# A change to a kernel

A Trainium2 kernel in raw Bass. Each change is traced through the code before it is run; then its result is given, and at the end why.

## The inputs

From the reference program:

~~~python
D_MODEL = 1024
BATCH = 1
SEQ = 512
DEPTH = 1
CTX_LEN = 256
GRID_W = 64
D_MIX = D_MODEL
D_ATTN = D_MIX // 2
D_CONV = D_MIX - D_ATTN
HEAD_DIM = 64
N_Q_HEADS = D_ATTN // HEAD_DIM
N_KV_HEADS = 2
GROUP = N_Q_HEADS // N_KV_HEADS
ROPE_AXIS_DIM = HEAD_DIM // 2
ROPE_THETA = 10000.0
Q_BLOCK = 128
CONV_WIDTH = 31
CONV_PAD = (CONV_WIDTH - 1) // 2
EPS = 1e-6
Q_LO, Q_HI = 0, D_ATTN
K_LO, K_HI = Q_HI, Q_HI + N_KV_HEADS * HEAD_DIM
V_LO, V_HI = K_HI, K_HI + N_KV_HEADS * HEAD_DIM
ZA_LO, ZA_HI = V_HI, V_HI + D_ATTN
GLU_LO, GLU_HI = ZA_HI, ZA_HI + 2 * D_CONV
ZC_LO, ZC_HI = GLU_HI, GLU_HI + D_CONV
D_IN = ZC_HI
N_MIXERS = 2
MIX_WIDTH = 3 * D_MODEL // 4
MEM_WIDTH = D_MODEL - MIX_WIDTH
MEM_HEADS = 4
MEM_HEAD_DIM = MEM_WIDTH // MEM_HEADS
MEM_TOKENS = 256
RWKV_HEADS = MIX_WIDTH // HEAD_DIM
DECAY_LORA = 64
ICLR_LORA = 64
GATE_LORA = 128
RWKV_COLS = 3 * MIX_WIDTH + DECAY_LORA + ICLR_LORA + GATE_LORA
RWKV_IN = RWKV_COLS + MEM_WIDTH
D_FF = 4 * D_MODEL
def setup_inputs(seed=0):
    out = dict(first_inputs(seed))
    for name, value in second_inputs(seed + 1).items():
        if name != "x":
            out[name + "_2"] = value
    return out
def setup_inputs(seed=0):
    import zlib
    import numpy as np
    out = dict(_drawn_inputs(seed))
    spreads = {}
    factors = {'ctx': 3.117,
     'b_mod': 2.964,
     'q_norm_w': 8.0,
     'k_norm_w': 8.0,
     'conv_b': 7.034,
     'conv_ln_w': 3.613,
     'conv_ln_b': 8.0,
     'b_pw': 5.864,
     'mem_norm_g_2': 8.0,
     'mem_q_norm_g_2': 8.0,
     'mem_k_norm_g_2': 8.0,
     'rw_w2_2': 4.837,
     'rw_a0_2': 3.578,
     'rw_k_k_2': 11.239,
     'rw_lnx_g_2': 11.696,
     'rw_lnx_b_2': 55.264,
     'norm_ffn_g_2': 3.637,
     'rw_r_k_2': 3.107}
    for name, (base, spread) in spreads.items():
        noise = np.random.default_rng([zlib.crc32(name.encode()), seed]).standard_normal(out[name].shape)
        drawn = base * np.exp(spread * noise) if base else spread * noise
        out[name] = jnp.asarray(drawn.astype(out[name].dtype))
    for name, factor in factors.items():
        out[name] = (out[name] * factor).astype(out[name].dtype)
    return out
~~~

## The kernel

This version passes the check below. Parts that the changes do not touch are left out, as marked.

~~~python
from contextlib import ExitStack
import numpy as np
import concourse.bass as bass
from concourse import mybir
F32 = mybir.dt.float32
F32R = mybir.dt.float32r
ALU = mybir.AluOpType
ACT = mybir.ActivationFunctionType
AX = mybir.AxisListType.X
P = 128
D = 1024
DK = D // P
S = 512
SC = 256
SM = 256
DH = 64
NQ = 4
CK = 4
TAPS = 31
PAD = (TAPS - 1) // 2
SKEYS = SC + S
KT = SKEYS // P
MT = SM // P
NP = 6
C = 64
NC = S // C
G = 4
NG = NC // G
LEVELS = (2, 4, 8, 16, 32)
FF = 4096 // P
HALVES = 2
FH_TILES = FF // HALVES
DOWN_BLOCKS = FH_TILES // DK
GRID_W = 64
EPS = 1e-6
GN_EPS = 64e-5
DECAY = float(np.exp(-0.5))
KK_LEAST = 1e-24
KK_SCALE = 2.0 ** 16
SIG_MOST = 1e18
RING = 6
SBUF_AT, SBUF_WORDS = 4128, 57344
UNITS = NQ * 2 * (S // P)
MUNITS = 2 * 2 * (S // P)
# ... lines 45 to 50 stand in the diff
VEC = [("norm_w", 8), ("b_shift", 8), ("b_scale", 8), ("b_gate", 8), ("qn", 1), ("kn", 1),
       ("conv_b", 4), ("ln_w", 4), ("ln_b", 4), ("b_pw", 4), ("conv_w", 4 * TAPS), ("mu", 20),
       ("w0", 6), ("a0", 6), ("k_k", 6), ("k_a", 6), ("r_k", 6), ("lnx_g", 6), ("lnx_b", 6),
       ("g_mix", 8), ("g_ffn", 8), ("g_mem", 8), ("mqn", 1), ("mkn", 1), ("cc", 16)]
AT = {}
_n = 0
for _k, _w in VEC:
    AT[_k] = _n
    _n += _w
NVEC = _n
LORA_AT, G2_AT = NVEC, NVEC + 768
NSMALL = NVEC + 2 * 768
MU_WDAD, MU_GD, MU_PAIR = 0, 1, 2
TAB = [("cos", S), ("sin", S), ("reset", S), ("rot", P), ("heads", P), ("ones", P), ("ident", P),
       ("before", P), ("upto", P), ("m1", P)] + [(f"m{b}", P) for b in LEVELS]
TAT = {}
_n = 0
for _k, _w in TAB:
    TAT[_k] = (_n, _w)
    _n += _w
NTAB = _n
BLOCKS = (["kmem0", "kmem1"]
          + [f"shift{k}" for k in range(DK)] + [f"scale{k}" for k in range(DK)] + ["vmem0", "vmem1"]
          + [f"{x}{i}" for i in range(CK) for x in "ag"]
          + ["k", "v"] + [f"q{j}" for j in range(NQ)] + [f"zc{i}" for i in range(CK)]
          + [f"za{j}" for j in range(NQ)] + [f"gate{k}" for k in range(DK)] + ["pw0", "pw1"]
          + [f"out{m}" for m in range(DK)]
          + ["wdad", "gd"] + [f"{x}_{p}" for p in range(NP) for x in "krv"] + ["qm0", "qm1"]
          + [f"mix{m}" for m in range(DK)]
          + [n for h in range(HALVES)
             for n in ([f"up{m}" for m in range(h * FH_TILES, (h + 1) * FH_TILES)]
                       + [f"down{h}_{m}_{b}" for m in range(DK) for b in range(DOWN_BLOCKS)])])
BLOCK_AT = {n: i for i, n in enumerate(BLOCKS)}
IN_BLOCKS = BLOCKS[BLOCK_AT["a0"]:BLOCK_AT["gate0"]]
SPLIT = IN_BLOCKS + [n for n in BLOCKS if n.startswith(("out", "mix", "up", "down"))]
SPLIT_AT = {n: i for i, n in enumerate(SPLIT)}
OUT_ORDER = (4, 5, 6, 7, 0, 1, 2, 3)
CAT_ORDER = (0, 1, 2, 3, 4, 6, 7, 5)
BESIDE_CHAIN = [[("k", 0, 2)], [("k", 2, 4)], [("k", 4, 6)], [("k", 6, DK)], [("r", 0, 1)], [("r", 1, 4)],
                [("r", 4, DK)]]
assert len(BESIDE_CHAIN) == NC - 1 and MU_CHAIN + NC - 1 + 3 == MUNITS + MAHEAD + 1
def beside_chain(p, x):
    return f"{x}_{p + 2}" if p + 2 < NP else {"k": "qm0", "r": "qm1"}[x]
def beside_level(p, b):
    last = {LEVELS[0]: ["gm"], LEVELS[1]: ["gv"], LEVELS[3]: ["gg"]}.get(b, []) if p else []
    following = {LEVELS[1]: ["v"], LEVELS[3]: ["bon"]}.get(b, []) if p + 1 < NP else []
    return [f"{x}_{p - 1}" for x in last] + [f"{x}_{p + 1}" for x in following]
QZ_BLOCKS = [f"q{j}" for j in range(NQ)] + [f"zc{i}" for i in range(CK)] + [f"za{j}" for j in range(NQ)]
def psum_order():
    o = [(n, 1, None) for n in ("mem_sum", "ctx_sum", "kmem0", "kmem1", "hs0", "hs1")]
    rotation = [None]
    def add(*names):
# ... lines 103 to 107 left out
    for n, x in enumerate(QZ_BLOCKS):
# ... lines 109 to 111 left out
        elif n <= NQ:
# ... lines 113 to 115 left out
    for i in range(UNITS + AHEAD + 1):
        if i < UNITS:
            o.append((f"s{i}", 2, pair % 3 * 2))
            pair += 1
        if 0 <= i - AHEAD < UNITS:
            o.append((f"pt{i - AHEAD}", 2, pair % 3 * 2))
# ... lines 122 to 124 left out
        v = i - AHEAD - 1
# ... lines 126 to 137 left out
    for p in range(NP):
# ... lines 139 to 166 left out
        elif not final:
# ... lines 168 to 176 left out
def psum_plan():
    last, count, at, plan = [None] * 8, [0] * 8, 0, {}
    for name, n, pinned in psum_order():
        here = at % 8 if pinned is None else at % 8 % 7 if pinned == ROTATE_7 else pinned
        count[here] += 1
        before = []
        for b in range(here, here + n):
            if last[b] is not None and last[b] not in before:
                before.append(last[b])
            last[b] = name
        assert name not in plan, name
        plan[name] = (here, n, count[here], before)
        at = here + n
    return plan
def last_product(block):
    for g in ("shift", "scale", "gate"):
# ... lines 193 to 196 left out
def build(nc, small, tables, xT, ctxT, memT, weights, outT):
    plan = psum_plan()
    with ExitStack() as ctx:
        room = [SBUF_AT]
        placed = {}
        def sb(name, *shape):
            words = int(np.prod(shape[1:]))
            placed[name] = room[0]
            t = nc.alloc_sbuf_tensor_at(name, list(shape), F32, offset=4 * room[0])
# ... lines 206 to 208 left out
        def over(name, base, at, *shape):
            return nc.alloc_sbuf_tensor_at(name, list(shape), F32R, offset=4 * (placed[base] + at))
        def sem(name):
            return ctx.enter_context(nc.semaphore(name))
# ... lines 213 to 229 left out
        SMALLT = sb("small_temps", P, 256)
# ... lines 231 to 246 left out
        PR = region(8 * S, AHEAD + 1, SKEYS)
        PT = region(8 * S + (AHEAD + 1) * SKEYS, 2, SKEYS)
# ... lines 249 to 273 left out
        MPR = region(inputs + 4 * S, MAHEAD + 1, SM)
        MPT = region(inputs + 6 * S, 2, SM)
        CATH = over("mixed_high", "work", 0, P, DK, S)
        CATL = over("mixed_low", "work", half, P, DK, S)
        SQ2 = region(inputs, DK, S)
        WH = [over("in_weights_high", "work", 0, P, 2, D)]
        WL = [over("in_weights_low", "work", DK * S, P, 2, D)]
        WH.append(over("out_weights_high", "work", 0, P, 2, D))
        WL.append(over("out_weights_low", "work", 16 * S, P, 2, D))
        WH.append(over("weights_high", "work", 2 * FH_TILES * S, P, 2, D))
        WL.append(over("weights_low", "work", 2 * FH_TILES * S + 2 * D, P, 2, D))
        OUTH = over("gated_high", "normed", 0, P, DK, S)
        OUTL = over("gated_low", "work", DK * S, P, DK, S)
        SQ1 = QZ.rearrange("p a b c -> p (a b) c")
        FS = region(0, FH_TILES, S)
        FL = over("hidden_low", "work", 0, P, FH_TILES, S)
        FH = over("hidden_high", "work", FH_TILES * S, P, FH_TILES, S)
        UH = over("normed_high", "mixed", 0, P, DK, S)
        UL = over("normed_low", "normed", 0, P, DK, S)
        assert half + DK * S <= 2 * FH_TILES * S and 2 * FH_TILES * S + 4 * D <= WORKW
        def col(name, i=0, rows=slice(0, P)):
            return SV[rows, AT[name] + i:AT[name] + i + 1]
        def cols(name, i, n):
            return SV[:, AT[name] + i:AT[name] + i + n]
        def tab(name):
            return TB[:, TAT[name][0]:TAT[name][0] + TAT[name][1]]
        def tab4(name):
            return tab(name)[:, None, :].to_broadcast([P, G, P])
        NEG = SMALLT[:, 0:12]
        KA1 = SMALLT[:, 12:18]
        MU1 = SMALLT[:, 18:38]
        SILU_C = SMALLT[:, 38:54].rearrange("p (k w) -> p k w", k=DK)
        SILU_E = SMALLT[:, 54:70]
        ROWMAX, NEGMAX, ROWSUM, ROWINV = (SMALLT[:, 72 + 4 * i:76 + 4 * i] for i in range(4))
        ELC = [SMALLT[:, 96 + i * NC:96 + (i + 1) * NC] for i in range(2)]
        full = [sem(f"psum_full{b}") for b in range(8)]
        free = [sem(f"psum_free{b}") for b in range(8)]
        slot = [sem(f"slot_loaded{i}") for i in range(RING)]
        tables_in, small_in, mem_in, x_in, ctx_in = map(
            sem, ("tables_in", "small_in", "mem_in", "x_in", "ctx_in"))
        token_tables_in = sem("token_tables_in")
        mod_block_used = sem("mod_block_used")
        squares, rstd, normed = sem("squares_ready"), sem("rstd_ready"), sem("normed_ready")
        res_squares = sem("residual_squares_ready")
        c_exp, c_den, c_sig, c_ready = map(sem, ("c_exp", "c_den", "c_sigmoid", "c_silu_ready"))
        mod_ready = sem("modulation_ready")
        consts_ready = sem("derived_columns_ready")
        sig_exp, sig_den, sig_out = map(sem, ("sigmoid_exp", "sigmoid_denominator", "sigmoid_ready"))
        head_sq, head_rs = sem("head_squares_ready"), sem("head_rstd_ready")
        q_ready, k_ready = sem("q_ready"), sem("k_ready")
        zeroed = sem("zeroed")
        negmax, probs_scaled, pt_used = sem("negmax_ready"), sem("probs_scaled"), sem("row_sums")
# ... lines 326 to 332 stand in the diff
        bd_ready, v_ready = sem("a_b_blocks_ready"), sem("v_blocks_ready")
        k_blocks, r_ready, key_step, gn_done = map(sem, ("k_blocks_ready", "r_blocks_ready", "key_step", "gn_done"))
        x_first = sem("inverse_started")
        gn_sq, gn_rs = sem("gn_squares"), sem("gn_rstd")
        w_high, w_low, half_used = map(sem, ("weights_high_ready", "weights_low_ready", "first_down_block_used"))
        cat_high, cat_low = sem("mixed_high_ready"), sem("mixed_low_ready")
        out_high, out_low = sem("gated_high_ready"), sem("gated_low_ready")
        u_high, u_low = sem("normed_high_ready"), sem("normed_low_ready")
        h_relu, h_high, h_low = map(sem, ("hidden_relu", "hidden_high_ready", "hidden_low_ready"))
        out_stored = sem("out_stored")
        act_step, vec_step = sem("act_step"), sem("vec_step")
        def bank(name, w=None, rows=slice(0, P)):
            b, n, _, _ = plan[name]
            return psum[rows, b * S:b * S + (w or n * S)]
        def bank4(name):
            return bank(name).rearrange("p (g t) -> p g t", g=G)
        def is_full(name):
            return full[plan[name][0]], plan[name][2]
        def is_free(name):
            return free[plan[name][0]], plan[name][2]
        def group(q):
            return 0 if q < SPLIT_AT["out0"] else 1 if q < SPLIT_AT["mix0"] else 2
        def split_used(q):
            name = SPLIT[q]
            if not name.startswith("down"):
                return is_full({"k": "kx", "v": "vx"}.get(name, name))
            product, b = name.rsplit("_", 1)
            if int(b) == DOWN_BLOCKS - 1:
# ... lines 361 to 366 stand in the diff
            ins.then_inc(free[plan[name][0]], 1)
        sigmoids = ([(f"g{i}", True, is_free(f"a{i}")) for i in range(CK)]
                    + [(f"zc{i}", False, is_free(f"zc{i}")) for i in range(CK)]
                    + [(f"za{j}", False, is_free(f"za{j}")) for j in range(NQ)]
                    + [(f"conv{i}", False, (conv_act, i + 1)) for i in range(CK)]
                    + [("wd", False, (low_used, 1)), ("gd_sig", False, None)]
                    + [(f"{x}_{p}", True, None) for p in range(NP) for x in "wA"])
        sig_at, kept = {}, 0
        for n, (name, frees, _) in enumerate(sigmoids):
            kept += not frees
            sig_at[name] = (n, is_free(name) if frees else (sig_exp, kept))
        heads = ([("kmem0", is_free("kmem0")), ("kmem1", is_free("kmem1")), ("kx", (k_ready, 1)),
                  ("kc", is_free("kc"))] + [(f"q{j}", (q_ready, j + 1)) for j in range(NQ)]
                 + [("qm0", is_free("qm0")), ("qm1", is_free("qm1"))])
        head_at = {name: n for n, (name, _) in enumerate(heads)}
        block = ctx.enter_context(nc.Block())
        @block.sync
        def _(sp):
            sp.dma_start(MEM, memT).then_inc(mem_in, 16)
            sp.dma_start(TB[:, 3 * S:], tables[:, 3 * S:]).then_inc(tables_in, 16)
            sp.dma_start(SV[:], small).then_inc(small_in, 16)
            sp.dma_start(CTX, ctxT).then_inc(ctx_in, 16)
            mod_seen = 0
            for b, name in enumerate(BLOCKS):
                if b == BLOCK_AT["shift4"]:
                    sp.dma_start(X[:], xT).then_inc(x_in, 16)
                if b == BLOCK_AT["scale4"]:
                    sp.dma_start(TB[:, 0:3 * S], tables[:, 0:3 * S]).then_inc(token_tables_in, 16)
                if b >= RING:
                    before = last_product(BLOCKS[b - RING])
                    if before in SPLIT_AT and BLOCKS[b - RING] not in ("k", "v"):
                        sp.wait_ge(w_low, SPLIT_AT[before] + 1)
                    elif before is None:
                        mod_seen += 1
                        sp.wait_ge(mod_block_used, mod_seen)
                    else:
                        sp.wait_ge(*is_full(before))
                sp.dma_start(ring[:, b % RING, :], weights[b]).then_inc(slot[b % RING], 16)
            for m in range(DK):
                sp.wait_ge(*is_free(f"down{HALVES - 1}_{m}"))
                sp.dma_start(outT[:, m, :], X[:, m, :]).then_inc(out_stored, 16)
            sp.wait_ge(out_stored, 16 * DK)
        @block.gpsimd
        def _(pool):
            pool.memset(GLU, 0.0).then_inc(zeroed, 1)
            pool.memset(QZ, 0.0).then_inc(zeroed, 1)
            pool.wait_ge(*is_free(f"out{DK - 1}"))
            pool.memset(TZ, 0.0).then_inc(zeroed, 1)
            pool.wait_ge(*is_full("h1_sum"))
            for z in (ABD, BBD, KBD, RBD[0], VBD, H[0][:, 0, :]):
                pool.memset(z, 0.0).then_inc(zeroed, 1)
# ... lines 418 to 436 left out
        def _(pe):
            order = iter(psum_order())
            def take(name, w=None, rows=slice(0, P)):
                assert next(order)[0] == name, name
                for before in plan[name][3]:
                    pe.wait_ge(*is_free(before))
# ... lines 443 to 516 left out
            modulation("scale")
            modulation_turn("shift", MODROW[0])
            modulation_turn("scale", MODROW[1])
# ... lines 520 to 540 left out
            out = take("v_lo", SC)
            for t in range(SC // P):
                for k in range(DK):
                    last = pe.matmul(out[:, t * P:(t + 1) * P], CTX[:, k, t * P:(t + 1) * P],
                                     wt[:, k * P:(k + 1) * P], start=k == 0, stop=k == DK - 1)
            full_inc(last, "v_lo")
            for n, x in enumerate(QZ_BLOCKS):
                in_product(x, x)
                if n == 0:
                    pe.wait_ge(*is_free("vx"))
                    out = take("v_hi")
                    for t in range(S // P):
                        last = pe.transpose(out[:, t * P:(t + 1) * P], RS[:, 0, t * P:(t + 1) * P], tab("ident"))
                    full_inc(last, "v_hi")
                elif n <= NQ:
                    head_sums(3 + n)
                    rotate(n, f"q{n - 1}")
            def turn(name, tiles, src):
                out = take(name, tiles * P)
                for t in range(tiles):
                    last = pe.transpose(out[:, t * P:(t + 1) * P], src[:, t * P:(t + 1) * P], tab("ident"))
                full_inc(last, name)
            def beside_attention(i):
                name = BESIDE_ATTENTION.get(i)
                if name == "gate_t":
                    modulation_turn("gate", MODROW[0])
                if name == "cmean":
                    pe.wait_ge(conv_out, CK)
                    sum_over("cmean", lambda k: CV[:, k, :], CK, S)
                if name == "cvar":
                    pe.wait_ge(conv_sq, 1)
                    sum_over("cvar", lambda k: SQ[:, k, :], CK, S)
                if name in [f"pw{n}" for n in range(CK)]:
                    n = int(name[2])
                    pe.wait_ge(conv_act, CK)
                    wt = loaded(f"pw{n // 2}")
                    out = take(name)
                    for k in range(CK):
                        at = (n % 2 * CK + k) * P
                        last = pe.matmul(out, wt[:, at:at + P], CV[:, k, :], start=k == 0, stop=k == CK - 1)
                    full_inc(last, name)
            modulation("gate")
            pe.wait_ge(k_ready, 1)
            pe.wait_ge(*is_free("kc"))
            pe.wait_ge(*is_free("v_hi"))
            for i in range(UNITS + AHEAD + 1):
                if i < UNITS:
                    j, h, qt = i // 8, i // 4 % 2, i % 4
                    pe.wait_ge(q_ready, j + 1)
                    s = take(f"s{i}")
                    q = QZ[:, h, j, qt * P:(qt + 1) * P]
                    pe.matmul(s[:, 0:S], q, KTT[:, 0:S], start=True, stop=True)
# ... lines 593 to 599 stand in the diff
                if v >= 0:
                    j, h, qt = v // 8, v // 4 % 2, v % 4
                    if v % 8 == 0:
                        o = take(f"o{j}")
                    pe.wait_ge(*is_free(f"pt{v}"))
                    for t in range(KT):
                        last = pe.matmul(o[h * DH:(h + 1) * DH, qt * P:(qt + 1) * P],
                                         VT[:, t, h * DH:(h + 1) * DH],
                                         PT[:, v % 2, t * P:(t + 1) * P], start=t == 0, stop=t == KT - 1)
                    if v % 8 == 7:
                        full_inc(last, f"o{j}")
            def gated_tile(n, k):
                pe.wait_ge(out_low, n + 1)
            for m in range(DK):
                full_inc(split_product(f"out{m}", take(f"out{m}"), lambda k: OUTH[:, k, :], lambda k: OUTL[:, k, :],
                                       order=OUT_ORDER, each=gated_tile if m == 0 else None), f"out{m}")
            sum_over("h1_sum", lambda k: SQ1[:, k, :], DK, S, each=(res_squares, 1))
            project("wdad", "wdad", lambda k: U[:, k, :], each=(normed, 3 + DK))
            project("gd", "gd", lambda k: U[:, k, :])
            def memory_unit(i):
                if i < MUNITS:
                    j, h, qt = i // 8, i // 4 % 2, i % 4
                    pe.wait_ge(*is_free(f"qm{j}"))
# ... lines 623 to 629 stand in the diff
                    j, h, qt = v // 8, v // 4 % 2, v % 4
                    if v % 8 == 0:
                        outs["mo"] = take(f"mo{j}")
                    pe.wait_ge(*is_free(f"et{v}"))
                    for t in range(MT):
                        last = pe.matmul(outs["mo"][h * DH:(h + 1) * DH, qt * P:(qt + 1) * P],
                                         VMEM[:, t, (2 * j + h) * DH:(2 * j + h + 1) * DH],
                                         MPT[:, v % 2, t * P:(t + 1) * P], start=t == 0, stop=t == MT - 1)
                    if v % 8 == 7:
                        full_inc(last, f"mo{j}")
            outs = {}
            def project_part(name, lo, hi):
                x = name[0]
                wt = loaded(name)
                if lo == 0:
                    outs[x] = take(name)
                for k in range(lo, hi):
                    last = pe.matmul(outs[x], wt[:, k * P:(k + 1) * P], U[:, k, :], start=k == 0, stop=k == DK - 1)
                if hi == DK:
                    full_inc(last, name)
            def low_rank(p):
                pe.wait_ge(low_used, 1)
                for x, src in (("w", TZ[:, 0, :]), ("A", TZ[:, 1, :])):
                    one(f"{x}_{p}", SV[:, LORA_AT + p * P:LORA_AT + (p + 1) * P], src)
            def kk_sum(p):
                pe.wait_ge(kk_sq, p + 1)
                one(f"kks_{p}", tab("heads"), HS[:, 0, :])
            def bonus_sum(p):
                pe.wait_ge(bonus_in, p + 1)
                one(f"bon_{p}", tab("heads"), T2)
            def gn_mean(p):
                pe.wait_ge(*is_free(f"y_{p}_{NG - 1}"))
                one(f"gm_{p}", tab("heads"), CAT[:, p, :])
            def gn_square(p):
                pe.wait_ge(gn_sq, p + 1)
                one(f"gv_{p}", tab("heads"), HS[:, 1, :])
            def gate_low_rank(p):
                pe.wait_ge(sig_out, sig_at["gd_sig"][0] + 1)
                one(f"gg_{p}", SV[:, G2_AT + p * P:G2_AT + (p + 1) * P], SGD)
            def four(name, *terms):
                out = take(name).rearrange("p (g t) -> p g t", g=G)
                for c in range(G):
                    for n, (stationary, moving) in enumerate(terms):
                        last = pe.matmul(out[:, c, :], stationary[:, c, :], moving[:, c, :],
                                         start=n == 0, stop=n == len(terms) - 1)
                full_inc(last, name)
            def turn4(name, src):
                out = take(name).rearrange("p (g t) -> p g t", g=G)
                for c in range(G):
                    last = pe.transpose(out[:, c, :], src[:, c, :], tab("ident"))
                full_inc(last, name)
# ... lines 681 to 690 left out
            for p in range(NP):
# ... lines 692 to 706 left out
                for b in LEVELS:
# ... lines 708 to 724 left out
                    if p == NP - 1:
                        memory_unit(2 * LEVELS.index(b))
# ... lines 727 to 735 left out
                    if p == NP - 1:
                        memory_unit(2 * LEVELS.index(b) + 1)
# ... lines 738 to 788 left out
                elif p + 1 < NP:
# ... lines 790 to 817 left out
        def _(act):
# ... lines 819 to 823 left out
            def rms(name, out, w, scale, eps, done):
                act.wait_ge(*is_full(name))
                free_inc(act.activation(out, bank(name, w), ACT.Ln, bias=eps, scale=scale), name)
                act.wait_ge(*is_free(name))
                act.activation(out, out, ACT.Exp, scale=-0.5).then_inc(done, 1)
            def sigmoid(name, src, out=None, bias=0.0, scale=-1.0, rows=slice(0, P)):
# ... lines 830 to 833 left out
                act.activation(e, src, ACT.Exp, bias=bias, scale=scale).then_inc(exp_done[0], 1)
                act.wait_ge(sig_den, n + 1)
                link(act.activation(e, e, ACT.Ln))
                act.activation(e if out is None else out, e, ACT.Exp, scale=-1.0).then_inc(sig_out, 1)
# ... lines 838 to 840 left out
            def head_squares(name, w=S, weight=None, rot_before=None):
# ... lines 842 to 844 left out
                if weight is not None:
                    if rot_before is not None:
                        act.wait_ge(*is_free(rot_before))
                    free_inc(act.activation(QW[:, 0:w], bank(name, w), ACT.Copy, scale=weight), name)
# ... lines 849 to 853 left out
            def copy_out(name, out, w=None, before=None):
# ... lines 855 to 862 left out
            act.activation(SILU_E, cols("cc", 0, 2 * DK), ACT.Exp, scale=-1.0).then_inc(c_exp, 1)
# ... lines 864 to 867 left out
            act.activation(SILU_E, SILU_E, ACT.Exp, scale=-1.0).then_inc(c_sig, 1)
# ... lines 869 to 880 left out
            rms("x_sum", RS[:, 0, :], S, 1.0 / D, EPS, rstd)
            modulation_rows("scale", MODROW[1])
            def weights_high(q):
                first = q < 2 or group(q) != group(q - 2)
                if not first:
                    act.wait_ge(*split_used(q - 2))
                elif group(q) == 0:
                    act.wait_ge(*is_full("x_sum"))
                elif group(q) == 1:
                    act.wait_ge(*is_full("cvar"))
                else:
                    act.wait_ge(*is_full(f"y_{NP - 1}_{NG - 1}"))
                b = BLOCK_AT[SPLIT[q]]
                act.wait_ge(slot[b % RING], 16 * (b // RING + 1))
                act.activation(WH[group(q)][:, q % 2, :], ring[:, b % RING, :], ACT.Copy).then_inc(w_high, 1)
            weights_high(0)
            weights_high(1)
            for k in range(DK):
                act.wait_ge(normed, 2 + k)
                act.activation(UH[:, k, :], U[:, k, :], ACT.Copy).then_inc(u_high, 1)
            copy_out("vmem", VMEM.rearrange("p a b -> p (a b)"))
            for n, x in enumerate(IN_BLOCKS):
                if n + 2 < len(IN_BLOCKS):
                    weights_high(n + 2)
                if x[0] == "g":
                    act.wait_ge(*is_full(x))
                    sigmoid(x, bank(x))
                if x == "k":
                    head_norm("kx", weight=col("kn"))
                    head_norm("kc", SC)
                if x == "v":
                    copy_out("vx", RS[:, 0, :])
                    flat = VT.rearrange("p a b -> p (a b)")
                    copy_out("v_lo", flat[:, 0:SC], SC)
                if x == "q0":
                    copy_out("v_hi", flat[:, SC:SKEYS], S)
                if x[0] == "q":
                    head_squares(x, weight=col("qn"), rot_before=f"rot{x[1]}")
                if n > SPLIT_AT["q0"] and n <= SPLIT_AT["q0"] + NQ:
                    head_rstd(IN_BLOCKS[n - 1])
                if x[0] == "z":
                    act.wait_ge(*is_full(x))
                    sigmoid(x, bank(x))
            def exp_scores(i, base, s_name, t_name, probs, n, w):
                act.wait_ge(negmax, base + i + 1)
                if i >= n:
                    act.wait_ge(*is_full(f"{t_name}{i - n}"))
                free_inc(act.activation(probs[:, i % n, :], bank(f"{s_name}{i}", w), ACT.Exp,
                                        bias=NEGMAX[:, i % 4:i % 4 + 1], scale=DH ** -0.5,
                                        accum_out=ROWSUM[:, i % 4:i % 4 + 1]), f"{s_name}{i}")
            act.wait_ge(q_ready, NQ)
            modulation_rows("gate", MODROW[0])
# ... lines 933 to 942 stand in the diff
                    act.wait_ge(*is_free("cmean"))
                    act.activation(SQ[:, 0:CK, :], CV, ACT.Square).then_inc(conv_sq, 1)
                if i == 16:
                    rms("cvar", RS[:, 1, :], S, 1.0 / (CK * P), EPS, conv_rs)
                if 18 <= i < 18 + CK:
                    act.wait_ge(conv_ln, i - 17)
                    sigmoid(f"conv{i - 18}", CV[:, i - 18, :])
            weights_high(SPLIT_AT["out0"])
            weights_high(SPLIT_AT["out0"] + 1)
            for k in OUT_ORDER:
                act.wait_ge(*is_free(f"o{k}" if k < NQ else f"pw{k - NQ}"))
                act.activation(OUTH[:, k, :], CAT[:, k, :], ACT.Copy).then_inc(out_high, 1)
            for m in range(DK):
                if m + 2 < DK:
                    weights_high(SPLIT_AT["out0"] + m + 2)
                act.wait_ge(*is_free(f"out{m}"))
                act.activation(SQ1[:, m, :], X[:, m, :], ACT.Square).then_inc(res_squares, 1)
            rms("h1_sum", RS[:, 0, :], S, 1.0 / D, EPS, rstd)
            def shift_start(name, n, out):
                act.wait_ge(*is_full(name))
                act.activation(out, bank(name), ACT.Copy, scale=MU1[:, n:n + 1]).then_inc(partial, 1)
            act.wait_ge(consts_ready, 1)
            shift_start("wdad", MU_WDAD, T1)
            shift_start("gd", MU_GD, T2)
            act.wait_ge(*is_free("wdad"))
            sigmoid("wd", T1[0:DH, :], scale=-2.0, rows=slice(0, DH))
            act.wait_ge(*is_free("gd"))
            sigmoid("gd_sig", T2, out=SGD)
            def memory_unit(i):
                if i < MUNITS:
                    exp_scores(i, UNITS, "e", "et", MPR, MAHEAD + 1, SM)
                if 0 <= i - MAHEAD < MUNITS:
                    copy_out(f"et{i - MAHEAD}", MPT[:, (i - MAHEAD) % 2, :], SM)
            def pair_inputs(p):
                if p:
                    act.wait_ge(bd_ready, p)
                    act.wait_ge(r_ready, p)
                for i, (x, out) in enumerate((("w", EL), ("A", AV))):
                    act.wait_ge(*is_full(f"{x}_{p}"))
                    sigmoid(f"{x}_{p}", bank(f"{x}_{p}"), out=out, bias=NEG[:, i * NP + p:i * NP + p + 1])
                shift_start(f"k_{p}", MU_PAIR + 3 * p, K0)
                act.wait_ge(scan_done, p + 1)
                act.activation(T1, T1, ACT.Exp, scale=-DECAY)
                link(act.activation(EL, LG, ACT.Exp, scale=-DECAY))
                act.activation(LG, LG, ACT.Exp, scale=DECAY).then_inc(exps_done, 1)
                act.wait_ge(*is_free(f"k_{p}"))
                if p:
                    act.wait_ge(*is_full(f"kks_{p - 1}"))
                act.activation(HS[:, 0, :], K0, ACT.Square, scale=col("k_k", p)).then_inc(kk_sq, 1)
                shift_start(f"r_{p}", MU_PAIR + 3 * p + 1, R0)
                act.wait_ge(*is_free(f"kks_{p}"))
                link(act.activation(HR[:, 0, :], HR[:, 0, :], ACT.Ln, scale=KK_SCALE))
                act.activation(HR[:, 0, :], HR[:, 0, :], ACT.Exp, scale=-0.5,
# ... lines 996 to 1016 left out
            for p in range(NP):
# ... lines 1018 to 1020 left out
                for b in LEVELS:
                    for g in range(NG):
                        copy_out(f"xt{b}_{p}_{g}", XT[g])
                    if p == NP - 1:
                        memory_unit(2 * LEVELS.index(b))
                        memory_unit(2 * LEVELS.index(b) + 1)
# ... lines 1027 to 1037 left out
                elif p + 1 < NP:
# ... lines 1039 to 1081 left out
        def _(vec):
# ... lines 1083 to 1129 left out
            modulation_columns("scale", 1, "b_scale")
# ... lines 1131 to 1161 left out
            def convolve(i, lo, hi):
                vec.wait_ge(*is_free(f"a{i}"))
                sums = (CV[:, i, :], CT)
                for t in range(lo, hi):
# ... lines 1166 to 1173 left out
                    elif t == 1:
# ... lines 1175 to 1192 left out
                rotary(1 + j, 4 + j)
                vec.tensor_tensor(QZ[0:DH, 0, j, :], T1[0:DH, :], HR[0:DH, j % 2, :], ALU.mult)
                vec.tensor_tensor(QZ[DH:P, 1, j, :], T1[DH:P, :], HR[DH:P, j % 2, :], ALU.mult).then_inc(q_ready, 1)
            taps = 0
            for n, x in enumerate(IN_BLOCKS):
                if n + 2 < len(IN_BLOCKS):
                    weights_low(n + 2)
                if x[0] == "g":
                    glu(int(x[1]))
                if x == "k":
                    vec.wait_ge(token_tables_in, 16)
                    vec.wait_ge(*is_free("kx"))
                    rotary(0, 2)
                    vec.tensor_tensor(KTT[:, SC:SKEYS], T1, HR[:, 0, :], ALU.mult).then_inc(k_ready, 1)
                    vec.wait_ge(head_rs, 4)
                    free_inc(scaled_product(KTT[:, 0:SC], bank("kc", SC), col("kn"), HR[:, 1, 0:SC]), "kc")
                    vec.wait_ge(zeroed, 2)
                if n > SPLIT_AT["q0"] and n <= SPLIT_AT["q0"] + NQ:
                    queries(int(IN_BLOCKS[n - 1][1]))
                if x[0] == "z":
                    denominator(x)
                    s = sigmoid_of(x)
                    out = ZC if x[1] == "c" else ZA
                    free_inc(vec.tensor_tensor(out[:, int(x[2]), :], bank(x), s, ALU.mult), x)
                more = min(IN_TAPS[n], CK * TAPS - taps)
                while more:
                    lo = taps % TAPS
                    hi = min(lo + more, TAPS)
                    convolve(taps // TAPS, lo, hi)
                    taps += hi - lo
                    more -= hi - lo
            convolve(2, taps - 2 * TAPS, TAPS)
            def row_max(i, s_name, w):
                vec.wait_ge(*is_full(f"{s_name}{i}"))
                one = slice(i % 4, i % 4 + 1)
                link(vec.tensor_reduce(ROWMAX[:, one], bank(f"{s_name}{i}", w), AX, ALU.max))
                vec.tensor_scalar(NEGMAX[:, one], ROWMAX[:, one], -DH ** -0.5, None, ALU.mult).then_inc(negmax, 1)
            def divide(i, s_name, probs, n):
                vec.wait_ge(*is_free(f"{s_name}{i}"))
                one = slice(i % 4, i % 4 + 1)
                link(vec.reciprocal(ROWINV[:, one], ROWSUM[:, one]))
                vec.tensor_scalar(probs[:, i % n, :], probs[:, i % n, :], ROWINV[:, one], None,
                                  ALU.mult).then_inc(probs_scaled, 1)
            def gated_heads(j):
                vec.wait_ge(*is_full(f"o{j}"))
                free_inc(vec.tensor_tensor(CAT[:, j, :], bank(f"o{j}"), ZA[:, j, :], ALU.mult), f"o{j}")
            vec.wait_ge(*is_free("za3"))
            for i in range(UNITS + 1):
                if 24 <= i < 24 + CK:
                    n = i - 24
                    vec.wait_ge(*is_full(f"pw{n}"))
                    free_inc(scaled_product(CAT[:, NQ + n, :], bank(f"pw{n}"), col("b_pw", n), ZC[:, n, :], ALU.add),
# ... lines 1245 to 1254 stand in the diff
                    convolve(3, 3 * i, min(3 * i + 3, TAPS))
                if i == 4:
                    modulation_columns("gate", 2, "b_gate")
                if 13 <= i < 15:
                    vec.wait_ge(*is_full("cmean"))
                    for n in range(2 * (i - 13), 2 * (i - 12)):
                        ins = scaled_sum(CV[:, n, :], bank("cmean"), -1.0 / (CK * P), CV[:, n, :])
                    if i == 14:
                        free_inc(ins, "cmean")
                if 17 <= i < 17 + CK:
                    n = i - 17
                    vec.wait_ge(conv_rs, 1)
                    link(scaled_product(CV[:, n, :], CV[:, n, :], col("ln_w", n), RS[:, 1, :]))
                    vec.tensor_scalar(CV[:, n, :], CV[:, n, :], col("ln_b", n), None, ALU.add).then_inc(conv_ln, 1)
                if 19 <= i < 19 + CK:
                    n = i - 19
                    denominator(f"conv{n}")
                    s = sigmoid_of(f"conv{n}")
                    vec.tensor_tensor(CV[:, n, :], CV[:, n, :], s, ALU.mult).then_inc(conv_act, 1)
            gated_heads(NQ - 1)
            vec.wait_ge(conv_out, CK)
            weights_low(SPLIT_AT["out0"])
            for n, k in enumerate(OUT_ORDER):
                vec.wait_ge(out_high, n + 1)
                vec.tensor_tensor(OUTL[:, k, :], CAT[:, k, :], OUTH[:, k, :].bitcast(F32), ALU.subtract
                                  ).then_inc(out_low, 1)
            weights_low(SPLIT_AT["out0"] + 1)
            vec.wait_ge(*is_free("gate_t"))
            for m in range(DK):
                if m + 2 < DK:
                    weights_low(SPLIT_AT["out0"] + m + 2)
                vec.wait_ge(*is_full(f"out{m}"))
                free_inc(scaled_sum(X[:, m, :], bank(f"out{m}"), MOD[:, 2, m, 0:1], X[:, m, :]), f"out{m}")
            def normalise(n, row, gain, behind=None):
                vec.wait_ge(rstd, n)
                for k in range(DK + 1):
                    if k < DK:
                        scaled_product(U[:, k, :], X[:, k, :], col(gain, k), RS[:, row, :]).then_inc(normed, 1)
                    if k and behind:
                        behind(k - 1)
            normalise(4, 0, "g_mix")
            def shift_end(name, n, m, out):
                vec.wait_ge(partial, n)
                return scaled_sum(out[:, 1:S], bank(name)[:, 0:S - 1], col("mu", m), out[:, 1:S])
            free_inc(shift_end("wdad", 1, MU_WDAD, T1), "wdad")
            vec.wait_ge(*is_free("wdad"))
            vec.wait_ge(zeroed, 3)
            vec.tensor_copy(TZ[DH:P, 1, :], T1[DH:P, :])
            free_inc(shift_end("gd", 2, MU_GD, T2), "gd")
            denominator("wd", slice(0, DH))
            s = sigmoid_of("wd", slice(0, DH))
            vec.tensor_scalar(TZ[0:DH, 0, :], s, 2.0, -1.0, ALU.mult, ALU.add).then_inc(low_used, 1)
# ... lines 1307 to 1317 left out
            def memory_unit(i):
# ... lines 1319 to 1322 left out
                if 1 <= i <= MUNITS:
                    divide(i - 1, "e", MPR, MAHEAD + 1)
            def pair_input(p, x):
                i = "krv".index(x)
# ... lines 1327 to 1413 left out
            for p in range(NP):
                for g in range(NG):
                    vec.wait_ge(*is_full(f"nt_{p}_{g}"))
                    free_inc(vec.tensor_tensor(NT[g], bank4(f"nt_{p}_{g}"), tab4("before"), ALU.mult), f"nt_{p}_{g}")
# ... lines 1418 to 1422 left out
                for x, out, mask in (("mak", MAK, "before"), ("mrb", MRB, "upto"), ("mrk", MRK, "upto")):
# ... lines 1424 to 1427 left out
                for b in LEVELS:
# ... lines 1429 to 1434 left out
                    if p == NP - 1:
                        memory_unit(2 * LEVELS.index(b))
# ... lines 1437 to 1449 left out
                    if p == NP - 1:
                        memory_unit(2 * LEVELS.index(b) + 1)
# ... lines 1452 to 1507 left out
                elif p + 1 < NP:
# ... lines 1509 to 1540 left out
def tables_of_shapes():
# ... lines 1542 to 1561 left out
    t["before"] = same & (r < c)
# ... lines 1563 to 1574 left out
def kernel(**inputs):
# ... lines 1576 to 1589 left out
    def block(name):
# ... lines 1591 to 1595 left out
        for i, g in enumerate(("shift", "scale", "gate")):
# ... lines 1597 to 1606 left out
        if name[1:2] == "_":
            at = "krv".index(name[0])
# ... lines 1609 to 1675 left out
~~~

## The check

Each version is built for the chip and then run in the instruction-level simulator with its race detector on. The run must end, and the outputs must be finite and agree with the reference within bounds. A version can fail by a data race, a semaphore race, a deadlock, NaN or inf, wrong values, a read of memory that it has not written, or a refusal by the build. The simulator fills memory that was never written with NaN and refuses most reads of bytes that still belong to an earlier tile.

## Change 1, to the kernel above

~~~diff
--- before.py
+++ after.py
@@ -45,6 +45,7 @@
 MU_CHAIN = 2 * len(LEVELS)
 ROTATE_7 = -1
 AHEAD = 2
+SCALAR_DIVIDES = list(range(0, 24, 2))
 MAHEAD = 3
 IN_TAPS = [0] + [5] * 8 + [9, 6, 2, 2, 2, 1, 3, 4, 4, 4, 4, 3, 3]
 BESIDE_ATTENTION = {3: "gate_t", 12: "cmean", 16: "cvar", 23: "pw0", 24: "pw1", 25: "pw2", 26: "pw3"}
@@ -326,7 +327,7 @@
         conv_out, conv_sq, conv_rs, conv_ln, conv_act = map(
             sem, ("conv_out", "conv_squares", "conv_rstd", "conv_normed", "conv_act"))
         partial = sem("shift_partial")
-        inverse_ready = sem("inverse_sums_ready")
+        inverse_ready, act_scaled = sem("inverse_sums_ready"), sem("probs_scaled_by_scalar_engine")
         low_used = sem("tanh_placed")
         scan_done, exps_done = sem("log_decays_ready"), sem("decays_ready")
         kk_sq, kk_rs, bonus_in = sem("kk_squares"), sem("kk_rstd"), sem("bonus_in")
@@ -361,6 +362,9 @@
                 return is_full(product)
             firsts = [n for n in SPLIT if n.startswith("down") and not n.endswith(f"_{DOWN_BLOCKS - 1}")]
             return half_used, firsts.index(name) + 1
+        def is_scaled(v):
+            before = sum(u < v for u in SCALAR_DIVIDES)
+            return (act_scaled, before + 1) if v in SCALAR_DIVIDES else (probs_scaled, v - before + 1)
         def full_inc(ins, name):
             ins.then_inc(full[plan[name][0]], 1)
         def free_inc(ins, name):
@@ -593,7 +597,7 @@
                     full_inc(pe.matmul(s[:, S:SKEYS], q, KTT[:, S:SKEYS], start=True, stop=True), f"s{i}")
                 v = i - AHEAD
                 if 0 <= v < UNITS:
-                    pe.wait_ge(probs_scaled, v + 1)
+                    pe.wait_ge(*is_scaled(v))
                     turn(f"pt{v}", KT, PR[:, v % (AHEAD + 1), :])
                 beside_attention(i)
                 v = i - AHEAD - 1
@@ -623,7 +627,7 @@
                     one(f"e{i}", QMZ[:, h, j, qt * P:(qt + 1) * P], KMEM[:, j, :], SM)
                 v = i - MAHEAD
                 if 0 <= v < MUNITS:
-                    pe.wait_ge(probs_scaled, UNITS + v + 1)
+                    pe.wait_ge(*is_scaled(UNITS + v))
                     turn(f"et{v}", MT, MPR[:, v % (MAHEAD + 1), :])
                 v = i - MAHEAD - 1
                 if v >= 0:
@@ -933,10 +937,10 @@
             for i in range(UNITS + AHEAD):
                 if i < UNITS:
                     exp_scores(i, 0, "s", "pt", PR, AHEAD + 1, SKEYS)
-                if 1 <= i <= UNITS:
-                    act.wait_ge(inverse_ready, i)
+                if i - 1 in SCALAR_DIVIDES:
+                    act.wait_ge(inverse_ready, SCALAR_DIVIDES.index(i - 1) + 1)
                     act.activation(PR[:, (i - 1) % (AHEAD + 1), :], PR[:, (i - 1) % (AHEAD + 1), :], ACT.Copy,
-                                   scale=ROWINV[:, (i - 1) % 4:(i - 1) % 4 + 1]).then_inc(probs_scaled, 1)
+                                   scale=ROWINV[:, (i - 1) % 4:(i - 1) % 4 + 1]).then_inc(act_scaled, 1)
                 if i >= AHEAD:
                     copy_out(f"pt{i - AHEAD}", PT[:, i % 2, :], SKEYS)
                 if i == 14:
@@ -1245,10 +1249,12 @@
                              f"pw{n}")
                 if i < UNITS:
                     row_max(i, "s", SKEYS)
-                if i:
+                if i - 1 in SCALAR_DIVIDES:
                     vec.wait_ge(*is_free(f"s{i - 1}"))
                     one = slice((i - 1) % 4, (i - 1) % 4 + 1)
                     vec.reciprocal(ROWINV[:, one], ROWSUM[:, one]).then_inc(inverse_ready, 1)
+                elif i:
+                    divide(i - 1, "s", PR, AHEAD + 1)
                 if i >= 8 + AHEAD + 1 and (i - AHEAD - 1) % 8 == 0:
                     gated_heads((i - AHEAD - 1) // 8 - 1)
                 if i <= 10:
~~~

### Trace

**Step 1. The diff in order.**
- Constants: `SCALAR_DIVIDES = list(range(0, 24, 2))` gives 0, 2, ..., 22, twelve units.
- Semaphores: `act_scaled` is added beside `inverse_ready`.
- New helper `is_scaled(v)` maps a unit to a semaphore and a count.
- PE attention: the wait before `turn(f"pt{v}", ...)` uses the helper; PR slot v % 3.
- PE memory units: the same with `UNITS + v`; MPR slots.
- ACT attention loop: scaling of PR happens only for listed units and increments `act_scaled`.
- DVE attention loop: listed units get a reciprocal and `inverse_ready`; the others get `divide(i - 1, "s", PR, AHEAD + 1)`, which touches ROWINV, ROWSUM, PR and `probs_scaled`.

**Step 2. Names and limits.** `i - 1 in SCALAR_DIVIDES` parses as `(i - 1) in ...`. At DVE i = 0 it tests -1, which is false, and `elif i:` is false, so nothing is emitted. `divide` is defined above the loop. The printed semaphores number under 100 against the 256 on the core, of which some are reserved. The new one has an incrementer (ACT) and a waiter (PE).

**Step 3. Do the counts match?** UNITS = 4·2·4 = 32 and MUNITS = 16.
- v = 0: `(act_scaled, 1)`; ACT's first scaling is at i = 1.
- v = 1: before = 1, so `(probs_scaled, 1)`; DVE's first divide is at i = 2.
- v = 12: before = 6, so `(act_scaled, 7)`; 12 is the seventh entry.
- v = 13: before = 7, so count 7; DVE has divided 1, 3, 5, 7, 9, 11, 13, which is seven.
- v = 22: `(act_scaled, 12)`. v = 23: 12. v = 24: 13. v = 31: 20.
- Memory unit 0: v = 32 gives 21, the next DVE increment after 20. Memory unit 15: v = 47 gives 36 = 20 + 16.

Each of the two semaphores has one incrementing engine in the printed lines, in unit order. The old mixture of ACT then DVE on `probs_scaled` is gone. The counts agree.

**Step 4. `inverse_ready`.** DVE increments it at i = 1, 3, ..., 23. ACT waits `SCALAR_DIVIDES.index(i - 1) + 1`, which is 1 at i = 1, 7 at i = 13 and 12 at i = 23. No later ACT trip asks for a thirteenth. Every increment comes from DVE in order, so a wait can be met only by the intended one.

**Step 5. Is PR safe with two scaling engines?** Take unit 1, slot 1. ACT writes it in `exp_scores(1, ...)`, and the increment on that activation is `free` of s1. DVE in `divide` waits `is_free("s1")`, links the reciprocal, then rewrites `probs[:, 1, :]` in place and increments `probs_scaled` to 1. PE waits for 1 and transposes. ACT next writes slot 1 at i = 4 after `is_full("pt1")`, an increment attached to the last transpose.

For unit 2, slot 2: ACT exp, `free` of s2, DVE reciprocal, `inverse_ready` 2, ACT scaling, `act_scaled` 2, PE transpose, then exp(5) after pt2 full. The chain also orders ACT's own read after its own write. At the end, unit 31 in slot 1 is divided at DVE i = 32, the last trip of `range(UNITS + 1)`, and PE reads it at i = 33. Both paths are fully chained.

**Step 6. ROWINV has four slots and two readers. Can DVE overwrite one that ACT still reads?** Unit 4's reciprocal writes slot 0, read by ACT for unit 0. DVE first waits for `free` of s4. exp(4) waited for pt1 full, and PE issued pt1 after pt0, which had waited for `act_scaled` 1. So ACT's read finished. At the changeover, unit 24 writes slot 0 last read by ACT for unit 20: exp(24) waits for pt21, which PE issued after waiting on unit 20. Unit 26 against unit 22 is the same through pt23. Odd slots belong to DVE alone. There the reciprocal-to-scalar dependence is the one the vector page of the Trainium skill calls stale without a semaphore; `link(vec.reciprocal(...))` covers it. The body of `link` is left out.

**Step 7. ROWSUM and NEGMAX.** exp(i) writes ROWSUM slot i % 4 after `negmax` i + 1. DVE's `row_max(i)` follows the reciprocal of i - 4, issued at trip i - 3, on a strict FIFO engine; both branches still contain that reciprocal. NEGMAX slot i % 4 is rewritten at trip i, after trip i - 1 waited for `free` of s{i-2}, past exp(i-4). Both branches keep that wait: `divide` has `vec.wait_ge(*is_free(f"{s_name}{i}"))`.

**Step 8. Does a cycle arise?** PSUM pairs run s0 s1 s2 pt0 s3 pt1 s4 ..., three pairs, so s_i follows pt{i-4} and pt{i-2} follows s{i-1}. DVE trip i first needs s_i full, thus PE trip i - 1. That needs scaled(i-3), which is made in trip i - 2 by either engine, exp(i-2), and the copy of pt{i-4} in ACT trip i - 2. All are earlier trips.

At i = 2: DVE row_max(2) needs s2, no transpose; divide(1) needs exp(1). PE then issues pt0 after ACT trip 1. At i = 32, 33 PE asks for units 30 and 31, divided at DVE trips 31 and 32.

**Step 9. The convolution waits are tighter.** ACT trip 14 waits for `is_free("cmean")` from DVE trip 14. Before that DVE runs divide(13), needing exp(13) only. DVE trip 17 waits for `conv_rs` from ACT trip 16; PE's cvar there follows pt14, scaled by ACT in trip 15. ACT trip 18 blocks in `sigmoid("conv0")` until DVE trip 19. DVE trip 19 first needs s19 (PE trip 18: unit 16 from ACT trip 17, pt15 copied in ACT trip 17), exp(18), already issued ahead of the sigmoid, and o1 full from PE trip 18. Then it supplies the denominator. DVE trip 20's divide(19) needs exp(19), released by then. ACT trip 21 and DVE trip 22 repeat this, with divide(21) needing exp(21), ahead of the sigmoid. No cycle closes.

**Step 10. Legality and values.** The new DVE operands are SBUF PR of 768 words per partition and a [P, 1] pointer scalar, all starting at partition 0. The in-place output coincides exactly with the input, so the partial-overlap warning for 2-port mode does not apply. MPR, from the same `region` helper, already goes through `divide`; its body is left out. The product is exp times 1/rowsum on either engine. No new PSUM access appears.

**Step 11. Reuse after attention.** `OUTL` starts at work word 8·S. If `region` counts from that same base (its body is left out), it covers PR. DVE writes OUTL after `gated_heads(NQ - 1)` waits for o3 full, which follows every transpose and, through `is_free("pt31")`, every copy. The same wait covers DVE's own divides, since PE waited for `probs_scaled`, up to 20 for unit 31, before those transposes. ACT still waits for each pt full, so its later `weights_high` order is no weaker.

**Step 12. Weighing.** No fault was found in counts, slots or waits. The riskiest new access is DVE's in-place rewrite of PR between ACT's exponential and PE's transpose. It is closed by `vec.wait_ge(*is_free(...))` in `divide` and by `pe.wait_ge(*is_scaled(v))`. What remains is an unseen user of `probs_scaled` or `inverse_ready`. The forecast is a pass.

Verdict before the run: it passes the check (chance of passing: 94 in 100).

### Result

The version passed the check.

## Why change 1 passed

A near version failed with a semaphore race:

~~~text
SemaphoreRace: DVE (I-9415) increments semaphore 148:probs_scaled from 1 to 2 and is not ordered after PE (I-1326)'s wait for it >= 1, which can be met by Activation (I-7547) (incremented it to 1) and also by this update: on hardware the wait may pass after either.
~~~

From that version to this one:

~~~diff
--- before.py
+++ after.py
@@ -328,5 +328,5 @@
             sem, ("conv_out", "conv_squares", "conv_rstd", "conv_normed", "conv_act"))
         partial = sem("shift_partial")
-        inverse_ready = sem("inverse_sums_ready")
+        inverse_ready, act_scaled = sem("inverse_sums_ready"), sem("probs_scaled_by_scalar_engine")
         low_used = sem("tanh_placed")
         scan_done, exps_done = sem("log_decays_ready"), sem("decays_ready")
@@ -363,4 +363,7 @@
             firsts = [n for n in SPLIT if n.startswith("down") and not n.endswith(f"_{DOWN_BLOCKS - 1}")]
             return half_used, firsts.index(name) + 1
+        def is_scaled(v):
+            before = sum(u < v for u in SCALAR_DIVIDES)
+            return (act_scaled, before + 1) if v in SCALAR_DIVIDES else (probs_scaled, v - before + 1)
         def full_inc(ins, name):
             ins.then_inc(full[plan[name][0]], 1)
@@ -595,5 +598,5 @@
                 v = i - AHEAD
                 if 0 <= v < UNITS:
-                    pe.wait_ge(probs_scaled, v + 1)
+                    pe.wait_ge(*is_scaled(v))
                     turn(f"pt{v}", KT, PR[:, v % (AHEAD + 1), :])
                 beside_attention(i)
@@ -625,5 +628,5 @@
                 v = i - MAHEAD
                 if 0 <= v < MUNITS:
-                    pe.wait_ge(probs_scaled, UNITS + v + 1)
+                    pe.wait_ge(*is_scaled(UNITS + v))
                     turn(f"et{v}", MT, MPR[:, v % (MAHEAD + 1), :])
                 v = i - MAHEAD - 1
@@ -938,5 +941,5 @@
                     act.wait_ge(inverse_ready, SCALAR_DIVIDES.index(i - 1) + 1)
                     act.activation(PR[:, (i - 1) % (AHEAD + 1), :], PR[:, (i - 1) % (AHEAD + 1), :], ACT.Copy,
-                                   scale=ROWINV[:, (i - 1) % 4:(i - 1) % 4 + 1]).then_inc(probs_scaled, 1)
+                                   scale=ROWINV[:, (i - 1) % 4:(i - 1) % 4 + 1]).then_inc(act_scaled, 1)
                 if i >= AHEAD:
                     copy_out(f"pt{i - AHEAD}", PT[:, i % 2, :], SKEYS)
~~~

The weakest place is the hand-over of PR to PE, because two unordered engines now scale alternate units up to unit 23 (DVE alone scales the rest). In ACT's trip 1, `exp_scores(1, ...)` raises `free` of s1 before ACT scales unit 0. DVE's `divide(1, ...)` waits only for that `free`, so its increment may come before or after ACT's scaling of unit 0.

In the near version both engines incremented `probs_scaled` and PE waited `v + 1`. The message names this pair: PE's wait for >= 1 can be met by Activation (I-7547) or by DVE (I-9415). Had DVE's increment come first, PE could have transposed unit 0 before it was scaled. The message gives the rule: a wait must not be open to an increment that it does not count and that is ordered neither after the wait nor after the increments that it counts.

Here ACT ends in `.then_inc(act_scaled, 1)`, DVE alone increments `probs_scaled`, and PE uses `pe.wait_ge(*is_scaled(v))`. Unit 0 waits for `act_scaled` 1, unit 1 for `probs_scaled` 1, unit 22 for `act_scaled` 12, unit 31 for `probs_scaled` 20. Memory units continue from 21 to 36. In the kernel before the change, ACT made all 32 attention increments and DVE then the 16 memory ones. The printed lines let DVE's first memory unit follow attention. A chip run of this version: not run.

The trace in hindsight. The forecast was right. Step 3 decided it: one incrementing engine per semaphore, with the ranks recounted as 12 on `act_scaled`, and 20 plus 16 on `probs_scaled`. Its sentence on the mixture being "gone" touches the near fault without tracing how unit 1 can overtake unit 0. Steps 10 and 11 lean on the left-out body of `region`, step 6 on that of `link`, and steps 8 and 9 on PSUM order lines partly left out. The pass settles, for the simulator, the doubt in step 12 about an unseen user of `probs_scaled` or `inverse_ready`.

To carry over. When work that one engine did in order is split between two, check that no wait on a shared semaphore can be met by an increment that it does not count, unless that increment is ordered after the wait or after the increments that it counts, and recount each unit's rank on its own semaphore, including later phases that go on counting.
